# A change to a kernel

A Trainium2 kernel in Tile. Each change is traced through the code before it is run; then its result is given, and at the end why.

## The inputs

From the reference program:

~~~python
D_MODEL = 1024
BATCH = 1
SEQ = 2048
DEPTH = 1
CTX_LEN = 256
GRID_W = 64
M_HEADS = 4
M_DK = 128
M_DV = 128
M_QK = M_HEADS * M_DK
M_WIDTH = M_HEADS * M_DV
M_CHUNK = 128
CONV_K = 3
G_HEADS = 4
G_DK = 64
G_DV = 128
G_QK = G_HEADS * G_DK
G_WIDTH = G_HEADS * G_DV
G_RANK = 16
G_TAU = 16.0
G_CHUNK = 64
MIX_WIDTH = M_WIDTH + G_WIDTH
IN_COLS = 2 * M_QK + 2 * M_WIDTH + 4 * M_HEADS + 2 * G_QK + 2 * G_WIDTH + 2 * G_RANK
D_FF = ((8 * D_MODEL // 3 + 255) // 256) * 256
EPS = 1e-6
NEG = -1e30
kernel_name = "hymba_mlstm_gla_prefix_block"
_drawn_inputs = setup_inputs
def setup_inputs(seed: int = 0) -> dict:
    key = jax.random.key(seed)
    ks = jax.random.split(key, 24)
    f32 = jnp.float32
    D = D_MODEL
    def nrm(k, shape, s):
        return s * jax.random.normal(k, shape, f32)
    fb = jnp.linspace(3.0, 6.0, M_HEADS, dtype=f32)
    zb = jnp.zeros((M_HEADS,), f32)
    m_gate_base = jnp.concatenate([zb, fb, zb, fb])
    return {
        "x": nrm(ks[0], (BATCH, SEQ, D), 1.0),
        "c": nrm(ks[1], (BATCH, D), 1.0),
        "ctx": nrm(ks[2], (BATCH, CTX_LEN, D), 1.0),
        "c_ctx": nrm(ks[3], (D,), 1.0),
        "w_ada": nrm(ks[4], (DEPTH, D, 6 * D), 0.5 * D ** -0.5),
        "b_ada": nrm(ks[5], (DEPTH, 6 * D), 0.01),
        "g_mix": 1.0 + nrm(ks[6], (DEPTH, D), 0.02),
        "w_in": nrm(ks[7], (DEPTH, D, IN_COLS), D ** -0.5),
        "conv_w": nrm(ks[8], (DEPTH, CONV_K, CONV_K, 2 * M_QK), 1.0 / CONV_K),
        "m_gate_b": m_gate_base + nrm(ks[9], (DEPTH, 4 * M_HEADS), 0.1),
        "m_norm_g": 1.0 + nrm(ks[10], (DEPTH, M_WIDTH), 0.02),
        "g_gate_w": nrm(ks[11], (DEPTH, 2, G_RANK, G_QK), G_RANK ** -0.5),
        "g_gate_b": nrm(ks[12], (DEPTH, 2, G_QK), 0.01),
        "g_norm_g": 1.0 + nrm(ks[13], (DEPTH, G_WIDTH), 0.02),
        "w_out": nrm(ks[14], (DEPTH, MIX_WIDTH, D), MIX_WIDTH ** -0.5),
        "g_ffn": 1.0 + nrm(ks[15], (DEPTH, D), 0.02),
        "w_gu": nrm(ks[16], (DEPTH, D, 2 * D_FF), D ** -0.5),
        "w_down": nrm(ks[17], (DEPTH, D_FF, D), D_FF ** -0.5),
        "g_final": 1.0 + nrm(ks[18], (D,), 0.02),
    }
def setup_inputs(seed=0):
    import zlib
    import numpy as np
    out = dict(_drawn_inputs(seed))
    spreads = {}
    factors = {'ctx': 4.968,
     'c_ctx': 5.06,
     'b_ada': 4.703,
     'g_mix': 8.0,
     'm_norm_g': 64.0,
     'g_gate_w': 2.753,
     'g_gate_b': 64.0,
     'g_norm_g': 8.0,
     'g_ffn': 8.0,
     'g_final': 8.153,
     'conv_w': 5.372}
    for name, (base, spread) in spreads.items():
        noise = np.random.default_rng([zlib.crc32(name.encode()), seed]).standard_normal(out[name].shape)
        drawn = base * np.exp(spread * noise) if base else spread * noise
        out[name] = __import__('jax').numpy.asarray(drawn.astype(out[name].dtype))
    for name, factor in factors.items():
        out[name] = (out[name] * factor).astype(out[name].dtype)
    return out
~~~

## The kernel

This version passes the check below. Parts that the changes do not touch are left out, as marked.

~~~python
import math
from contextlib import ExitStack
import numpy as np
import concourse.bass as bass
import concourse.tile as tile
from concourse import mybir
from concourse._compat import with_exitstack
F32 = mybir.dt.float32
F32R = mybir.dt.float32r
BF16 = mybir.dt.bfloat16
U8 = mybir.dt.uint8
AF = mybir.ActivationFunctionType
ALU = mybir.AluOpType
P = 128
D = 1024
KT = 8
T = 2048
TCX = 256
NB = 4
BT = 512
HB = 256
NHB = 8
NH = 4
DFF = 2816
FT = 22
FPARTS = [2, 4, 4, 4, 4, 4]
NEG = -1e30
EPS = 1e-6
DKS = 128.0 ** -0.5
LEVELS = [64, 32, 16, 8, 4, 2, 1]
NG0, NG1, NM1, NG2, NM2 = 3, 2, 1, 1, 1
NGC, NMC = 1, 1
YB, YN = 1, 1
NZ = 1
LOFF = 50
STQ = dict(b='G', f='G', u='G')
BUFS = dict(gm=5, gla=11, glb=10, glu=4, mla=5, mlb=6, mlu=4, w=4, wr=2, mm=3, ps=5)
DBGP = False
TASKS, KEEP = [], []
C_BADA, C_GMIX, C_GFFN, C_GFIN, C_MN, C_GN, C_CONV, C_GGB, C_MGB, C_C, NPC = (
    0, 48, 56, 64, 72, 76, 80, 152, 156, 157, 173)
def unit_cols():
    r = np.arange
    u = {}
    for h in range(NH):
        u["q", h] = r(h * 128, h * 128 + 128)
        u["k", h] = r(512 + h * 128, 512 + h * 128 + 128)
        u["v", h] = r(1024 + h * 128, 1024 + h * 128 + 128)
        u["o", h] = r(1536 + h * 128, 1536 + h * 128 + 128)
        u["kq", h] = np.concatenate([r(2320 + h * 64, 2320 + h * 64 + 64), r(2064 + h * 64, 2064 + h * 64 + 64)])
        u["gv", h] = r(2576 + h * 128, 2576 + h * 128 + 128)
        u["gr", h] = r(3088 + h * 128, 3088 + h * 128 + 128)
    return u
UNIT_KEYS = [(n, h) for n in ("q", "k", "v", "o", "kq", "gv", "gr") for h in range(NH)]
UIDX = {k: i for i, k in enumerate(UNIT_KEYS)}
GATE_COLS = np.concatenate([np.arange(3600, 3632), np.arange(2048, 2052), np.arange(2056, 2060),
                            np.arange(2052, 2056), np.arange(2060, 2064)])
def pack(i):
    def units(w, cols):
        return np.ascontiguousarray(w[:, cols].reshape(KT, P, len(cols)).transpose(1, 0, 2))
    w_in = i["w_in"][0]
    uc = unit_cols()
    o = {}
    o["xT"] = i["x"][0].reshape(NB, BT, KT, P).transpose(0, 3, 2, 1)
    o["xtok"] = i["x"][0].reshape(NB, 4, P, D).transpose(0, 2, 1, 3)
    o["ctxT"] = i["ctx"][0].reshape(TCX, KT, P).transpose(2, 1, 0)
    o["win"] = np.stack([units(w_in, uc[k]) for k in UNIT_KEYS])
    o["wgate"] = units(w_in, GATE_COLS)
    o["wada0"] = i["w_ada"][0][:, :2 * D].reshape(KT, P, 2 * D)
    o["wada"] = np.stack([units(i["w_ada"][0], np.arange(u * P, u * P + P)) for u in range(16, 48)])
    o["wout"] = np.stack([units(i["w_out"][0], np.arange(u * P, u * P + P)) for u in range(KT)])
    o["wgu"] = np.stack([units(i["w_gu"][0], np.arange(P) + P * j + DFF * s) for j in range(FT) for s in range(2)])
    wd = []
    f0 = 0
    for n in FPARTS:
        blk = i["w_down"][0][f0 * P:(f0 + n) * P].reshape(n, P, KT, P)
        blk = blk.transpose(1, 2, 0, 3).reshape(P, n, KT, P).transpose(1, 0, 2, 3)
        wd.append(blk)
        f0 += n
    o["wdown"] = np.concatenate(wd)
    pc = np.zeros((P, NPC), np.float32)
    def col(c0, v):
        pc[:, c0:c0 + v.size // P] = v.reshape(-1, P).T
# ... lines 84 to 118 left out
IN_SHAPES = dict(
    xT=(NB, P, KT, BT), xtok=(NB, P, 4, D), ctxT=(P, KT, TCX), win=(28, P, KT, P), wgate=(P, KT, 48), wada0=(KT, P, 2 * D), wada=(32, P, KT, P),
    wout=(KT, P, KT, P), wgu=(2 * FT, P, KT, P), wdown=(FT, P, KT, P), pc=(P, NPC), w2=(33, NH, P),
    ident=(P, P), mneg=(P, 2, P), lmask=(P, len(LEVELS) * 128), rmask=(P, HB))
class Task:
    def __init__(self, gen, deps, prio):
        self.gen, self.deps, self.prio = gen, deps, prio
        self.done = self.tail = False
        self.wait = 0
@with_exitstack
def block_kernel(ctx: ExitStack, tc: tile.TileContext, I, out, dbg=None, upto=99):
    nc = tc.nc
    V, G, S, PE = nc.vector, nc.gpsimd, nc.scalar, nc.tensor
    ctx.enter_context(tc.manual_schedule(engines={mybir.EngineType.PE}))
    def dma(o, i, q=None):
        if LOFF and i.space == bass.MemoryType.DRAM:
            with tc.high_priority(LOFF if LOFF > 0 else None):
                return nc.sync.dma_start(o, i)
        if i.space != bass.MemoryType.DRAM:
            return {"S": nc.scalar, "G": nc.gpsimd, None: nc.sync}[STQ.get(q)].dma_start(o, i)
        return nc.sync.dma_start(o, i)
    const = ctx.enter_context(tc.tile_pool(name="const", bufs=1))
    act = ctx.enter_context(tc.tile_pool(name="act", bufs=1))
    wp = ctx.enter_context(tc.tile_pool(name="wp", bufs=BUFS["w"]))
    gen = ctx.enter_context(tc.tile_pool(name="gen", bufs=1))
    sm = ctx.enter_context(tc.tile_pool(name="sm", bufs=6))
    smd = ctx.enter_context(tc.tile_pool(name="smd", bufs=10))
    dr = ctx.enter_context(tc.tile_pool(name="dr", bufs=1, space=bass.MemoryType.DRAM))
    pmm = ctx.enter_context(tc.tile_pool(name="pmm", bufs=BUFS["mm"], space=bass.MemoryType.PSUM))
    pps = ctx.enter_context(tc.tile_pool(name="pps", bufs=BUFS["ps"], space=bass.MemoryType.PSUM))
    def ctile(shape, name, dt=F32, pool=const):
        return pool.tile(shape, dt, name=name)
    def alloc(tag, shape0):
        def f(shape=shape0, dt=F32):
            return gen.tile(list(shape), dt, name=tag, tag=tag, bufs=BUFS[tag])
        return f
    NOSYNC = mybir.DependencyInfo(mybir.DependencyClass.NoSync, mybir.DependencyReason.DATA)
    HS = (P, 2 * 129)
    M_ = alloc("gm", (P, BT))
    GA, GB, GU = alloc("gla", (P, HB)), alloc("glb", (P, HB)), alloc("glu", (P, HB))
    MA, MB, MU = alloc("mla", HS), alloc("mlb", HS), alloc("mlu", HS)
    def MM():
        return pmm.tile([P, BT], F32, name="mm")
    def PS(shape=(P, BT)):
        return pps.tile(list(shape), F32, name="ps")
    def small(n):
        return sm.tile([P, n], F32, name=f"sm{n}", tag=f"sm{n}")
    def dram(shape, name):
        return dr.tile(list(shape), F32, name=name)
    def loaded(name, shape, dt=F32, pool=const):
        t = ctile(shape, name, dt, pool)
        dma(t, I[name])
        return t
    def tb(b):
        return slice(b * BT, (b + 1) * BT)
    def hs_(b):
        return slice(b * HB, (b + 1) * HB)
    def cs(c):
        return slice(c * P, (c + 1) * P)
    pc = loaded("pc", [P, NPC])
    ident = loaded("ident", [P, P])
    def area(i, shape, dt=F32):
        return act.tile([P] + list(shape), dt, name=f"area{i}", tag=f"area{i}")
    def hpair(i, n=BT):
        ts = [area(2 * i + a, [4, 2, n], F32R) for a in range(2)]
        return [(ts[k // 4][:, k % 4, 0], ts[k // 4][:, k % 4, 1]) for k in range(KT)]
    first = []
    def dma_first(o, i):
        x = dma(o, i)
        if first:
            tc.add_manual_dep(x.ins, first[-1].ins.name, NOSYNC, reason="order of use")
        first.append(x)
    ctxv = area(4, [KT, TCX])
    ada = [area(i, [2, 2 * D]) for i in range(4)]
    for k in range(KT):
        dma_first(ada[k // 2][:, k % 2], I["wada0"][k])
        if k == 3:
            dma_first(ctxv, I["ctxT"])
    ones = ctile([P, P], "ones")
    G.memset(ones, 1.0)
    mhalf = ctile([P, 8], "mhalf")
    G.memset(mhalf, -0.5)
    cy = ctile([P, 16], "cy")
    ct = ctile([P, 16], "ct")
    V.tensor_scalar(cy, pc[:, C_C:C_C + 16], 0.5, None, ALU.mult)
    S.activation(ct, cy, AF.Tanh)
    csl = GU()[:, 0:KT * 32].rearrange("p (k c) -> p k c", c=32)
    G.memset(csl, 0.0)
    V.scalar_tensor_tensor(csl[:, :, 0:2], ct.rearrange("p (k c) -> p k c", c=2), 1.0,
                           cy.rearrange("p (k c) -> p k c", c=2), ALU.add, ALU.mult)
    cx1 = ctile([P, KT], "cx1")
    V.tensor_copy(cx1, csl[:, :, 0])
    convw = pc[:, C_CONV:C_CONV + 72]
    V.tensor_scalar(convw, convw, 0.5, None, ALU.mult)
    sgn = ctile([P, 1], "sgn")
    G.memset(sgn[0:64], 1.0 / 16)
    G.memset(sgn[64:128], -1.0 / 16)
    kqs = ctile([P, 1], "kqs")
    G.memset(kqs[0:64], 1.0)
    G.memset(kqs[64:128], 0.125)
# ... lines 219 to 248 left out
    d_mp = dram([2, P], "d_mp")
    zall = ctile([P, 2 * NZ, 2, 2, 64], "zall")
    zr = [zall[:, i] for i in range(2 * NZ)]
    def sq_acc(t, x, n, first):
        if first:
            S.activation(t[:, :n], x, AF.Square)
        else:
            q = PS()
            S.activation(q[:, :n], x, AF.Square)
            V.tensor_tensor(t[:, :n], t[:, :n], q[:, :n], ALU.add)
    def rstd(t, n, r):
        nj = n // P
        ps = PS()
        for j in range(nj):
            PE.matmul(ps[:, 2 * j:2 * j + 2], t[:, cs(j)], ones[:, 0:2], start=True, stop=True)
        V.tensor_scalar(r[:, :nj], ps[:, 0:2 * nj:2], 1.0 / D, EPS, ALU.mult, ALU.add)
        G.tensor_tensor(r[:, :nj], r[:, :nj], mhalf[:, :nj], ALU.pow)
    def diag(t, n, r):
        for j in range(n // P):
            V.tensor_scalar(t[:, cs(j)], ident, r[:, j:j + 1], None, ALU.mult)
    def rows_bc(t, n):
        bc = PS()
        PE.matmul(bc[:, :n], ones, t[:, :n], start=True, stop=True)
        return bc
    def modulate(k, x, t, n, bc, Ac, Bc, h):
        V.scalar_tensor_tensor(t, x, Ac[:, k:k + 1], bc[:, :n], ALU.mult, ALU.mult)
        S.activation(h[k][0], t, AF.Identity, bias=Bc[:, k:k + 1])
        if k % 2:
            S.activation(t, t, AF.Identity, bias=Bc[:, k:k + 1])
            G.tensor_tensor(h[k][1], t, h[k][0].bitcast(F32), ALU.subtract)
        else:
            V.scalar_tensor_tensor(h[k][1], t, Bc[:, k:k + 1], h[k][0].bitcast(F32), ALU.add, ALU.subtract)
    mrow = [MM(), MM(), MM(), PS()]
    ct_ = M_()
    rc_ = small(4)
    for k in range(KT):
# ... lines 285 to 292 left out
    bc_ctx = rows_bc(ct_, TCX)
    mrs = [M_() for _ in range(4)]
    for q in range(4):
        (S.copy if q % 2 else V.tensor_copy)(mrs[q][0:32], mrow[q][0:32])
    modc = ctile([P, 48, 2], "modc")
    mps = PS()
    for u in range(16):
        PE.matmul(mps[:, 2 * u:2 * u + 2], mrs[u // 4][0:32, cs(u % 4)], ident[0:32, 0:2], start=True, stop=True)
    V.tensor_tensor(modc[:, 0:16], mps[:, 0:32].rearrange("p (u c) -> p u c", c=2),
                    pc[:, C_BADA:C_BADA + 16, None].broadcast_to([P, 16, 2]), ALU.add)
    a1 = ctile([P, 2, KT], "a1")
    b1 = ctile([P, 2, KT], "b1")
    for c in range(2):
        V.scalar_tensor_tensor(a1[:, c], modc[:, 8:16, c], 1.0, pc[:, C_GMIX:C_GMIX + 8], ALU.add, ALU.mult)
# ... lines 307 to 311 left out
    KINDS = ("f", "n", "x", "b", "g", "m")
    queue = {k: [] for k in KINDS}
    active = {k: [] for k in KINDS}
    limit = {"f": 2, "n": 2, "x": 1, "b": 1, "g": NG0, "m": NM1}
    pend = [[], []]
    ada_todo, ada_left, ada_st = [], [32], []
    def add(kind, g, *deps, prio=0):
        t = Task(g, deps, prio)
        queue[kind].append(t)
        queue[kind].sort(key=lambda t: t.prio)
        return t
    def advance(t):
# ... lines 324 to 329 left out
            if v == "tail":
                t.tail, t.wait = True, 1
            elif v:
                t.wait = v - 1
        except StopIteration:
            t.done = True
            KEEP.append(t.gen)
        if DBGP:
            t.n = getattr(t, "n", 0) + 1
            TASKS.append((t.gen.__name__ + f".{t.n}", id(t.gen), a, nc.next_id()))
    def tasks_step():
        for kind in KINDS:
            act_ = active[kind]
            for t in list(act_):
                advance(t)
            act_[:] = [t for t in act_ if not t.done]
            for t in list(queue[kind]):
                if sum(not x.tail for x in act_) >= limit[kind]:
                    break
                if all(d.done for d in t.deps):
                    queue[kind].remove(t)
                    act_.append(t)
                    advance(t)
                    if t.done:
                        act_.remove(t)
    nstep, late, last = [0], [], [None]
    def after_step():
        old, pend[0], pend[1] = pend[0], pend[1], []
        for f in old:
            f()
        nstep[0] += 1
        for _ in range(2 if nstep[0] % 4 == 0 else 1):
            if ada_todo:
                ada_rest(ada_todo.pop(0))
        tasks_step()
        for f in late:
            f()
        late.clear()
    def dma_later(o, i):
        d = nc.sync.dma_start(o, i)
        if last[0]:
            tc.add_manual_dep(d.ins, last[0].ins.name, NOSYNC, reason="not before this step")
    def defer(f):
        pend[1].append(f)
    def need(ts):
        while pend[0] or pend[1] or not all(t.done for t in ts):
            after_step()
    def load_w(src, n=P):
        ws = []
        for a in range(2):
            r = wp.tile([P, 4, n], F32, name="wr", tag="wr", bufs=BUFS["wr"])
            dma(r, src[:, 4 * a:4 * a + 4])
            w = wp.tile([P, 2, 4, n], F32R, name="w", tag="w")
            S.copy(w[:, 0], r)
            for i in (0, 2):
                G.tensor_tensor(w[:, 1, i:i + 2], r[:, i:i + 2], w[:, 0, i:i + 2].bitcast(F32), ALU.subtract)
            ws.append(w)
        return ws
    def proj(w, h, n, m=P, mid=None):
        ps = MM()
        o = ps[0:m, 0:n]
        for k in range(KT):
            if mid and k == 4:
                mid()
            wk = w[k // 4]
            PE.matmul(o, wk[:, 0, k % 4], h[k][0], start=(k == 0), stop=False)
            PE.matmul(o, wk[:, 0, k % 4], h[k][1], start=False, stop=False)
            last[0] = PE.matmul(o, wk[:, 1, k % 4], h[k][0], start=False, stop=(k == KT - 1))
        return o
    units = []
    def unit(src, fn, *args, n=P, hold=1):
        units.append((src, n, fn, args, hold))
    def do(fn, *args):
        units.append((None, 0, fn, args, 0))
    def run_units():
        pre = {}
        for i, (src, n, fn, args, hold) in enumerate(units):
            if src is None:
                fn(*args)
                continue
            w = pre.pop(i) if i in pre else load_w(src, n)
            j = next((j for j in range(i + 1, len(units)) if units[j][0] is not None), None)
            m0 = nc.next_id() if DBGP else 0
            for step, _ in enumerate(fn(w, *args)):
                if DBGP:
                    TASKS.append((f"U_{fn.__name__}{[a for a in args if isinstance(a, (int, str))]}_{step}", i, m0, nc.next_id()))
                if step + 1 == hold and j is not None:
                    pre[j] = load_w(units[j][0], units[j][1])
                after_step()
                m0 = nc.next_id() if DBGP else 0
    def consts():
        for a in range(2):
            t = M_()[:, :448]
            dma(t, I["lmask"][:, 448 * a:448 * a + 448])
            G.tensor_copy(lmask[:, 448 * a:448 * a + 448], t)
        t = M_()[:, :2 * P].rearrange("p (d t) -> p d t", d=2)
        dma(t, I["mneg"])
        G.tensor_copy(mneg, t)
    def zero_z():
        for t in zr:
            G.memset(t[0:64, 0], 0.0)
            G.memset(t[64:128, 1], 0.0)
    mneg = ctile([P, 2, P], "mneg", BF16)
    lmask = ctile([P, len(LEVELS) * P], "lmask", U8)
    rmask = MU()[:, :HB]
    dma(rmask, I["rmask"])
# ... lines 436 to 440 left out
    HA = [0, 3, 2, 1]
    XA = [6, 5, 3]
    TA = [None, 7, 5, 3]
    hT, xraw = {}, {}
    ctx_over = [False]
    def hx(b):
        return hc if b == "c" else hT[b]
    def norm_x(b):
        r = rx[b]
        if b == 0:
            t = M_()
            for k in range(KT):
                sq_acc(t, xraw[b][:, k], BT, k == 0)
            yield 2
            rstd(t, BT, r)
        else:
# ... lines 457 to 465 left out
            yield
            while b > 1 and (ada_left[0] if b == 2 else not ctx_over[0]):
                yield
            t = M_()
        diag(t, BT, r)
        yield 1 if b else YN
        bc = rows_bc(t, BT)
        h = hpair(HA[b])
        for k in range(KT):
            if b == 3:
                if k == 4:
                    yield
                    bc = rows_bc(t, BT)
                x = M_()
                dma(x, I["xT"][b][:, k])
            else:
                x = xraw[b][:, k]
            modulate(k, x, x, BT, bc, a1[:, 0], b1[:, 0], h)
        hT[b] = h
    rx = [ctile([P, 4], f"rx{b}") for b in range(NB)]
    def load_x(b):
        xraw[b] = area(XA[b], [KT, BT])
        for a in range(2):
            dma_later(xraw[b][:, 4 * a:4 * a + 4], I["xT"][b][:, 4 * a:4 * a + 4])
    def bt_task(src, dst):
# ... lines 491 to 498 left out
        for h in range(NH):
            m = GA([P, HB])
            V.tensor_scalar(m, zs[h // 2][:, h % 2 * HB:h % 2 * HB + HB], 0.0, None, ALU.min)
            ms.append(m)
        for z in zs:
            S.activation(z, z, AF.Abs)
            last = S.activation(z, z, AF.Exp, scale=-1.0)
        for z in zs:
            ln = S.activation(z, z, AF.Ln, bias=1.0)
            tc.add_manual_dep(ln.ins, last.ins.name, NOSYNC, reason="one table load")
            last = ln
        for h in range(NH):
# ... lines 511 to 513 left out
            V.tensor_tensor_scan(o[64:128][:, ::-1], rmask[64:128], m[64:128][:, ::-1], 0.0, ALU.mult, ALU.subtract)
            dma(dst(h), o)
        yield 2
    def silu2(y, t, out_):
        S.activation(t, y, AF.Tanh)
        V.scalar_tensor_tensor(out_, t, 1.0, y, ALU.add, ALU.mult)
    def transposes(ps, src, n):
        for j in range(n // P):
            PE.transpose(ps[:, cs(j)], src[:, cs(j)], ident)
    def gla_e(kk, bt):
        e = GB([P, HB])
        ev = e.rearrange("p (c t) -> p c t", t=P)
        bv = bt.rearrange("p (c t) -> p c t", t=P)
        G.tensor_tensor(ev[0:64], bv[0:64, :, P - 1:P].broadcast_to([64, 2, P]), bv[0:64], ALU.subtract)
        G.tensor_tensor(ev[64:128], bv[64:128], bv[64:128, :, 0:1].broadcast_to([64, 2, P]), ALU.subtract)
        S.activation(e, e, AF.Exp, scale=1.0 / 16)
        V.tensor_tensor(e, e, kk, ALU.mult)
        dec = smd.tile([P, 2], F32, name="dec", tag="dec")
        S.activation(dec[0:64], bv[0:64, :, P - 1], AF.Exp, scale=1.0 / 16)
        S.activation(dec[64:128], bv[64:128, :, 0], AF.Exp, scale=-1.0 / 16)
        return e, dec
    def logsig(f, n):
        t = MB()
        S.activation(t[:, :n], f[:, :n], AF.Abs)
        S.activation(t[:, :n], t[:, :n], AF.Exp, scale=-1.0)
        S.activation(t[:, :n], t[:, :n], AF.Ln, bias=1.0)
        V.scalar_tensor_tensor(t[:, :n], f[:, :n], 0.0, t[:, :n], ALU.min, ALU.subtract)
        return t
    def scan2(o, i, n, op, init):
        on = ones[:, 0:1].broadcast_to([P, n])
        V.tensor_tensor_scan(o[0:64, :n], on[0:64], i[0:64, :n], init, ALU.mult, op)
        V.tensor_tensor_scan(o[64:128, :n][:, ::-1], on[64:128], i[64:128, :n][:, ::-1], init, ALU.mult, op)
    mctx = ctile([P, 1], "mctx")
    wsc = ctile([P, 2, 2, 4], "wsc")
    def ctx_gates():
        ic, fc = MA([P, TCX]), MA([P, TCX])
# ... lines 550 to 559 left out
        V.tensor_tensor(gcx, ic, bc_, ALU.subtract)
        gmx = ctile([P, 1], "gmx")
        V.tensor_reduce(gmx, gcx, mybir.AxisListType.X, ALU.max)
        V.tensor_tensor(mctx[0:64], gmx[0:64], bc_[0:64, TCX - 1:TCX], ALU.add)
# ... lines 564 to 567 left out
        ps = PS()
# ... lines 569 to 571 left out
    def ctx_state_g(h):
# ... lines 573 to 580 left out
        ps = PS()
        transposes(ps, e, TCX)
        kt = GB([P, TCX])
        S.copy(kt, ps[:, :TCX])
        yield
        ps = PS()
        for a in range(2):
            PE.matmul(ps[:, cs(a)], kt[:, cs(a)], gv[:, cs(a)], start=True, stop=True)
        s0 = GB([P, TCX])
        S.copy(s0, ps[:, 0:TCX])
        so = GB([P, P])
        V.scalar_tensor_tensor(so[0:64], s0[0:64, 0:P], dec[0:64, 1:2], s0[0:64, P:2 * P], ALU.mult, ALU.add)
# ... lines 593 to 596 left out
    def scaled_keys(ps, ws):
        kw = []
        for d in range(2):
            t = MB([P, HB])
            for c in range(2):
                S.activation(t[:, cs(c)], ps[:, cs(c)], AF.Copy, scale=ws(c, d))
            kw.append(t)
        return kw
    def ctx_state_m(h):
# ... lines 606 to 609 left out
        ps = PS()
        transposes(ps, kc, TCX)
        kw = scaled_keys(ps, lambda c, d: wsc[:, c, d, h:h + 1])
        yield
        ci = MB([P, 2, 129])
        ps = PS()
        for d in range(2):
            for a in range(2):
                PE.matmul(ps[:, 129 * d:129 * d + 129], kw[d][:, cs(a)], vt[:, a], start=(a == 0), stop=(a == 1))
        S.copy(ci.rearrange("p d e -> p (d e)"), ps[:, 0:258])
        dma(d_cf0[h], ci[:, 0])
        dma(d_cb[h, :, 15], ci[:, 1])
        yield
    gT = ctile([P, P], "gT")
# ... lines 624 to 626 left out
    def m_tables():
# ... lines 628 to 644 left out
        mlb = mt[:, 0:P]
        BR = mt[0:68, P:P + 32].rearrange("p (j c) -> p j c", c=16)
        mst = mt[0:68, P + 32:P + 49]
        mm = mt[0:68, P + 64:P + 96].rearrange("p (j c) -> p j c", c=16)
# ... lines 649 to 673 left out
        ps = PS()
# ... lines 675 to 686 left out
        def cf_tile(b):
            if b not in cfs:
                cfs[b] = MU([P, 2, 129])
            return cfs[b]
# ... lines 691 to 739 left out
    def state_g(h):
        sf, kk, bt, gv, e, kt, dec = {}, {}, {}, {}, {}, {}, {}
        def sf_tile(b):
            if b not in sf:
                sf[b] = GU([P, 2, P])
            return sf[b]
        dma(sf_tile(0)[0:64, 0], d_s0[h, 0:64])
        for i in range(NHB + 3):
# ... lines 748 to 754 left out
            if b >= 0:
                s = sf_tile(b)
                us = GB([P, HB])
                S.copy(us[64:128], ps[64:128, :HB])
                dma(d_us[h, :, 2 * b:2 * b + 2].rearrange("p c e -> p (c e)"), us[64:128], 'u')
                for c in range(2):
                    if 2 * b + c < 15:
# ... lines 762 to 765 left out
            if 0 <= b < NHB:
                kt[b] = GB([P, HB])
                S.copy(kt[b], ps[:, HB:2 * HB])
                gv[b] = GA([P, HB])
                dma(gv[b], d_gv[h, b])
            b = i - 1
            if 0 <= b < NHB:
                e[b], dec[b] = gla_e(kk[b], bt[b])
            while i < NHB and not tk["bt", i].done:
                yield
            if i < NHB:
# ... lines 777 to 796 left out
    def head_norm(hs, al):
        ss = small(2)
        junk = al([P, HB])
        for c in range(2):
            S.activation(junk[:, cs(c)], hs[:, cs(c)], AF.Square, accum_out=ss[:, c:c + 1])
        V.tensor_scalar(ss, ss, 1.0 / P, EPS, ALU.mult, ALU.add)
        G.tensor_tensor(ss, ss, mhalf[:, 0:2], ALU.pow)
        for c in range(2):
            S.activation(hs[:, cs(c)], hs[:, cs(c)], AF.Copy, scale=ss[:, c:c + 1])
        return junk
    def head_out(hs, junk, i, b):
        ps = PS()
        transposes(ps, hs, HB)
        S.activation(junk, ps[:, :HB], AF.Copy, scale=ncol[:, i:i + 1])
        dma(d_hn[i, :, hs_(b)], junk, 'h')
    def scan_m(h, b):
# ... lines 813 to 816 left out
        for d in range(2):
            r0 = d * 64 + h * 16 + 2 * b
            Dt, W = MB([P, HB]), MA([P, HB])
            dma(Dt.rearrange("p (c t) -> p c t", t=P), d_nm[None, r0:r0 + 2].broadcast_to([P, 2, P]))
            dma(W.rearrange("p (c t) -> p c t", t=P), d_wi[None, r0:r0 + 2].broadcast_to([P, 2, P]))
            G.tensor_tensor(Dt.rearrange("p (c t) -> p c t", t=P), Dt.rearrange("p (c t) -> p c t", t=P),
                            mneg[:, d:d + 1].broadcast_to([P, 2, P]), ALU.add)
            for c in range(2):
                S.activation(Dt[:, cs(c)], Dt[:, cs(c)], AF.Exp, bias=gT[:, r0 + c:r0 + c + 1])
            V.tensor_tensor(W, W, qT, ALU.mult)
            Ds.append(Dt)
            Ws.append(W)
        yield
        sps = PS()
# ... lines 831 to 833 left out
        for d in range(2):
            r0 = d * 64 + h * 16 + 2 * b
            C = MU([P, 2, 129])
            dma(C, (d_cf if d == 0 else d_cb)[h, :, 2 * b:2 * b + 2])
            Cs.append(C)
            V.scalar_tensor_tensor(Ds[d], sps[:, :HB], DKS, Ds[d], ALU.mult, ALU.mult)
        yield
        pvs = []
        for c in range(2):
            ps = PS()
            pv = ps[:, 0:258].rearrange("p (d e) -> p d e", d=2)
            for d in range(2):
                PE.matmul(pv[:, d], Ds[d][:, cs(c)], va[:, c], start=True, stop=False)
                PE.matmul(pv[:, d], Ws[d][:, cs(c)], Cs[d][:, c], start=False, stop=True)
            pvs.append(pv)
        hs = MB([P, HB])
        for c in range(2):
# ... lines 851 to 855 left out
            V.reciprocal(rc, rc)
            S.activation(hs[:, cs(c)], pv[:, 0, 0:P], AF.Copy, scale=rc[:, 0:1])
            V.scalar_tensor_tensor(hs[:, cs(c)], pv[:, 1, 0:P], rc[:, 1:2], hs[:, cs(c)], ALU.mult, ALU.add)
        junk = head_norm(hs, MB)
# ... lines 860 to 863 left out
    def gla_att(h, b, bt, QQ, KK):
        while not zfree:
            yield
        zp = zfree.pop()
        att = GB([P, HB])
        attv = att.rearrange("p (c t) -> p c t", t=P)
        def masked(li, ps):
            V.copy_predicated(attv, lmask[:, None, li * P:(li + 1) * P].broadcast_to([P, 2, P]),
                              ps.rearrange("p (c t) -> p c t", t=P))
        def make(li):
            hh = LEVELS[li]
            n = HB // (2 * hh)
            vw = lambda t: t.rearrange("p (n two h) -> p n two h", two=2, h=hh)
            e = GB([P, HB])
            ref = vw(bt)[:, :, 0, hh - 1:hh].broadcast_to([P, n, hh])
            G.tensor_tensor(vw(e)[:, :, 0], ref, vw(bt)[:, :, 0], ALU.subtract)
            G.tensor_tensor(vw(e)[:, :, 1], vw(bt)[:, :, 1], ref, ALU.subtract)
            S.activation(e, e, AF.Exp, scale=1.0 / 16)
            z = zr[zp[li % 2]].rearrange("p two c t -> p two (c t)").rearrange("p two (n h) -> p two n h", h=hh)
            V.tensor_tensor(z[0:64, 1], vw(e)[0:64, :, 1], vw(QQ)[0:64, :, 1], ALU.mult)
# ... lines 884 to 886 left out
        def level(m, ps):
            li, x, z = m
            hh = LEVELS[li]
            nn = P // (2 * hh)
            for c in range(2):
                rv = z[:, :, c * nn:(c + 1) * nn].rearrange("p two n h -> p n two h")
                PE.matmul(ps[:, cs(c)].rearrange("p (n two h) -> p n two h", two=2, h=hh), x[:, cs(c)], rv,
                          start=True, stop=True)
        made = [make(0), make(1)]
        yield 2
        for li in (2, 4, 6):
# ... lines 898 to 901 left out
            if li == 2:
                S.copy(att, halves[0])
                masked(0, halves[1])
            else:
# ... lines 906 to 909 left out
        ps = PS()
        level(made[0], ps[:, 0:HB])
        for c in range(2):
            PE.matmul(ps[:, HB + c * P:HB + c * P + P], KK[:, cs(c)], QQ[:, cs(c)], start=True, stop=True)
        zfree.append(zp)
        masked(5, ps[:, 0:HB])
        masked(6, ps[:, HB:2 * HB])
        return att
    def gla_in(h, b):
        KK, QQ, bt = GA([P, HB]), GA([P, HB]), GA([P, HB])
        dma(KK, d_kq[h, b, :, 0])
        dma(QQ, d_kq[h, b, :, 1])
        dma(bt, d_bt[h, :, hs_(b)])
        return KK, QQ, bt
    def gla_out(h, b, att, QQ, bt):
        ee = GB([P, HB])
        S.activation(ee, bt, AF.Exp, scale=sgn)
        V.tensor_tensor(ee, ee, QQ, ALU.mult)
        gv, st = GA([P, HB]), GU([P, HB])
        dma(gv, d_gv[h, b])
        dma(st.rearrange("p (c e) -> p c e", e=P), d_s[h, :, 2 * b:2 * b + 2])
        yield
        ops = PS()
        for c in range(2):
            PE.matmul(ops[:, cs(c)], att[:, cs(c)], gv[:, cs(c)], start=True, stop=False)
            PE.matmul(ops[:, cs(c)], ee[:, cs(c)], st[:, cs(c)], start=False, stop=True)
        hs = GB([P, HB])
        S.copy(hs, ops[:, :HB])
        junk = head_norm(hs, GB)
        yield "tail"
        head_out(hs, junk, 4 + h, b)
        yield
    def scan_ga(h, b):
        KK, QQ, bt = gla_in(h, b)
        att = yield from gla_att(h, b, bt, QQ, KK)
        dma(d_att[h, b], att, 'a')
        yield
    def scan_gb(h, b):
        QQ, bt, att = GA([P, HB]), GA([P, HB]), GB([P, HB])
        dma(QQ, d_kq[h, b, :, 1])
        dma(bt, d_bt[h, :, hs_(b)])
        dma(att, d_att[h, b])
        yield from gla_out(h, b, att, QQ, bt)
    def scan_g(h, b):
        KK, QQ, bt = gla_in(h, b)
        att = yield from gla_att(h, b, bt, QQ, KK)
        yield from gla_out(h, b, att, QQ, bt)
    def ada_rest(u):
        if not ada_st:
            ada_st.append(area(4, [4, KT, P]))
        st = ada_st[0][:, u % 4]
        dma_later(st, I["wada"][u - 16])
        G.tensor_tensor(st, st, cx1[:, :, None].broadcast_to([P, KT, P]), ALU.mult)
        G.tensor_tensor(st[:, 0:4], st[:, 0:4], st[:, 4:8], ALU.add)
        V.tensor_tensor(st[:, 0:2], st[:, 0:2], st[:, 2:4], ALU.add)
        V.tensor_tensor(st[:, 0], st[:, 0], st[:, 1], ALU.add)
        def fin():
            ps = PS()
            PE.matmul(ps[:, 0:2], st[:, 0], ones[:, 0:2], start=True, stop=True)
            V.tensor_scalar(modc[:, u], ps[:, 0:2], pc[:, C_BADA + u:C_BADA + u + 1], None, ALU.add)
            ada_left[0] -= 1
        defer(fin)
    def gate_rows(w, blocks):
        for b in blocks:
            n = TCX if b == "c" else BT
            z = proj(w, hx(b), n, 48)
            zs = M_()
            S.copy(zs[0:32, :n], z[0:32])
            S.activation(zs[32:48, :n], z[32:48], AF.Identity, bias=pc[32:48, C_MGB:C_MGB + 1])
            dma(d_zgc if b == "c" else d_zg[:, tb(b)], zs[32:48, :n])
            dma(d_glrc if b == "c" else d_glr[:, tb(b)], zs[0:32, :n])
            yield
    def tok_unit(w, kind, h, blocks):
        for b in blocks:
            n = TCX if b == "c" else BT
            z = proj(w, hx(b), n)
            t = M_()
            S.copy(t[:, :n], z)
            def fin(b=b, n=n, t=t):
                o = M_([P, 4 * 129])
                ps = PS()
                transposes(ps, t, n)
                if kind == "v":
                    nch = n // P
                    tv = o[:, 0:nch * 129].rearrange("p (c e) -> p c e", e=129)
                    S.copy(tv[:, :, 0:P], ps[:, :n].rearrange("p (c e) -> p c e", e=P))
                    G.memset(tv[:, :, P:P + 1], 1.0)
                    if b == "c":
                        dma(d_vc[h], o[:, :258])
                    else:
                        dma(d_v[h, 2 * b:2 * b + 2].rearrange("n p e -> p n e"), o.rearrange("p (n e) -> p n e", n=2))
                else:
                    S.copy(o[:, :n], ps[:, :n])
                    if b == "c":
                        dma(d_gvc[h], o[:, :n])
                    else:
                        dma(d_gv[h, 2 * b:2 * b + 2].rearrange("n p e -> p n e"),
                            o[:, :n].rearrange("p (n e) -> p n e", n=2))
            defer(fin)
            if (kind, h, b) == ("v", NH - 1, "c"):
                ctx_over[0] = True
            yield
    def k_ctx(w, h):
        z = proj(w, hc, TCX)
        t = M_()
        u, y = t[:, :TCX], t[:, TCX:2 * TCX]
        S.copy(u, z)
        cwc = lambda j: convw[:, (4 + h) * 9 + j:(4 + h) * 9 + j + 1]
        V.tensor_scalar(y, u, cwc(4), None, ALU.mult)
        V.scalar_tensor_tensor(y[:, 1:TCX], u[:, 0:TCX - 1], cwc(3), y[:, 1:TCX], ALU.mult, ALU.add)
        V.scalar_tensor_tensor(y[:, 0:TCX - 1], u[:, 1:TCX], cwc(5), y[:, 0:TCX - 1], ALU.mult, ALU.add)
        silu2(y, u, u)
        dma(d_kc[h], u)
        yield
    def conv_unit(w, kind, h):
        ci = h if kind == "q" else 4 + h
        dst = d_qT if kind == "q" else d_kT
        grid = lambda t: t.rearrange("p (r c) -> p r c", c=64)
        us, ys = {}, {}
        def tap(o, i, dy, dx):
            c0, c1 = max(0, 1 - dx), min(64, 65 - dx)
            o = o[:, :, c0:c1]
            cc = ci * 9 + dy * 3 + dx
            V.scalar_tensor_tensor(o, i[:, :, c0 + dx - 1:c1 + dx - 1], convw[:, cc:cc + 1], o, ALU.mult, ALU.add)
        def close(b):
            silu2(ys[b], us[b], us[b])
            dma(dst[h, :, tb(b)], us[b], 'c')
        def taps(b):
            u, y = grid(us[b]), grid(ys[b])
            if b > 0:
                for dx in range(3):
                    tap(grid(ys[b - 1])[:, 7:8], u[:, 0:1], 2, dx)
                for dx in range(3):
                    tap(y[:, 0:1], grid(us[b - 1])[:, 7:8], 0, dx)
                close(b - 1)
            for dx in range(3):
                tap(y[:, 1:8], u[:, 0:7], 0, dx)
            for dx in (0, 2):
                tap(y, u, 1, dx)
            for dx in range(3):
                tap(y[:, 0:7], u[:, 1:8], 2, dx)
            if b == NB - 1:
                close(b)
        for b in range(NB):
            z = proj(w, hx(b), BT)
            us[b], ys[b] = M_(), M_()
            S.copy(us[b], z)
            S.activation(ys[b], z, AF.Copy, scale=convw[:, ci * 9 + 4:ci * 9 + 5])
            late.append(lambda b=b: taps(b))
            yield
    def kq_unit(w, h, blocks):
        for b in blocks:
            n = TCX if b == "c" else BT
            z = proj(w, hx(b), n)
            kq = M_()
            if b == "c":
                S.copy(kq[0:64, :n], z[0:64])
                dma(d_kqc[h], kq[0:64, :n])
            else:
                S.activation(kq, z, AF.Copy, scale=kqs)
                for i in range(2):
                    for j in range(2):
                        dma(d_kq[h, 2 * b:2 * b + 2, 64 * i:64 * i + 64, j].rearrange("n p t -> p n t"),
                            kq[64 * j:64 * j + 64].rearrange("p (n t) -> p n t", n=2), 'k')
            yield
    def gate_unit(w, kind, h, blocks):
        i = h if kind == "o" else 4 + h
        for b in blocks:
            z = proj(w, hx(b), BT)
            t = M_()
            S.activation(t, z, AF.Tanh, scale=0.5)
            if kind == "gr":
                V.scalar_tensor_tensor(t, t, 1.0, z, ALU.add, ALU.mult)
            dma(d_o[i, :, tb(b)], t, 'o')
            yield
    a2 = ctile([P, KT], "a2")
    b2 = ctile([P, KT], "b2")
    tk = {}
    def win(name, h):
        return I["win"][UIDX[name, h]]
    def put(key, kind, g, *deps, prio=0):
        tk[key] = add(kind, g, *[tk[d] for d in deps], prio=prio)
    def bt_add(bs):
        for b in bs:
            put(("bt", b), "b", bt_task(d_glr[:, hs_(b)], lambda h, b=b: d_bt[h, :, hs_(b)]))
    def after_ctx_gates():
        put("btc", "b", bt_task(d_glrc, lambda h: d_btc[h]))
        put("cg", "m", ctx_gates())
    def prev(n, h):
        return [(n, h - 1)] if h else []
    load_x(0)
    unit(I["wgate"], gate_rows, ["c"], n=48)
    do(lambda: add("n", norm_x(0)))
    do(after_ctx_gates)
    unit(win("k", 0), k_ctx, 0)
    do(load_x, 1)
    unit(win("k", 1), k_ctx, 1)
    do(lambda: add("n", norm_x(1)))
    unit(win("k", 2), k_ctx, 2)
    do(load_x, 2)
    unit(win("k", 3), k_ctx, 3)
    PA = ["c", 0, 1]
    for h in range(NH):
        unit(win("kq", h), kq_unit, h, PA)
        if h == 0:
            do(lambda: add("n", norm_x(2)))
            do(lambda: add("n", norm_x(3)))
            do(ada_todo.extend, range(16, 48))
        if h == 0:
# ... lines 1119 to 1121 left out
            do(consts)
        do(lambda h=h: [put(("ga", h, b), "g", scan_ga(h, b), ("bt", b), prio=2 + b // 2) for b in range(4)])
        unit(win("gv", h), tok_unit, "gv", h, PA)
        if h == 3:
            do(lambda: [put(("xg", j), "g", ctx_state_g(j), "btc") for j in range(NH)])
    for h in range(NH):
        unit(win("v", h), tok_unit, "v", h, PA)
        do(lambda h=h: put(("xm", h), "m", ctx_state_m(h), "cg"))
    def ada_finish():
        for u in ada_todo:
            ada_rest(u)
        ada_todo.clear()
        need([])
        V.scalar_tensor_tensor(a2, modc[:, 32:40, 0], 1.0, pc[:, C_GFFN:C_GFFN + 8], ALU.add, ALU.mult)
        V.tensor_copy(b2, modc[:, 24:32, 0])
    def set_limits(g, m):
        limit["g"], limit["m"] = g, m
    def scans_g(hs, bs):
        for b in bs:
            for h in hs:
                put(("g", h, b), "g", scan_g(h, b), ("sg", h), prio=4 + b // 2)
    def scans_m(hs, bs):
        for b in bs:
            for h in hs:
                put(("m", h, b), "m", scan_m(h, b), ("sm", h), prio=4 + b // 2)
# ... lines 1147 to 1149 left out
    do(bt_add, range(4, 8))
    do(lambda: put("mt", "m", m_tables(), "cg", prio=-1))
    for h in range(NH):
        unit(win("v", h), tok_unit, "v", h, [2, 3])
        unit(win("k", h), conv_unit, "k", h)
        do(lambda h=h: put(("sm", h), "m", state_m(h), ("xm", h), "mt", *prev("sm", h)))
        unit(win("kq", h), kq_unit, h, [2, 3])
        unit(win("gv", h), tok_unit, "gv", h, [2, 3])
        do(lambda h=h: put(("sg", h), "g", state_g(h), ("xg", h), *prev("sg", h)))
        do(lambda h=h: [put(("g", h, b), "g", scan_gb(h, b), ("sg", h), ("ga", h, b), prio=1) for b in range(4)])
        unit(win("q", h), conv_unit, "q", h)
        do(scans_m, [h], range(4))
# ... lines 1162 to 1164 left out
    for bs in ([0, 1], [2, 3]):
        for n in ("o", "gr"):
            for h in range(NH):
                unit(win(n, h), gate_unit, n, h, bs)
        do(lambda bs=bs: [mix_part(b) for b in bs if b < 2])
    hv = {}
    def mix(b):
        j = b % 2
        if j not in hv:
            hv[j] = hpair(3 * j)
        for i in range(KT):
            if i and i % 2 == 0:
                yield
            hn, g = M_(), M_()
            dma(hn, d_hn[i, :, tb(b)])
            dma(g, d_o[i, :, tb(b)])
            if i < 4:
                V.scalar_tensor_tensor(hn, g, 1.0, hn, ALU.add, ALU.mult)
            else:
                G.tensor_tensor(hn, g, hn, ALU.mult)
            S.copy(hv[j][i][0], hn)
            (G if i % 2 else V).tensor_tensor(hv[j][i][1], hn, hv[j][i][0].bitcast(F32), ALU.subtract)
    def mix_part(b):
        put(("mix", b), "x", mix(b), *[(n, h, bb) for n in "gm" for h in range(NH) for bb in (2 * b, 2 * b + 1)])
    def norm_h(t, r, xs, h):
        rstd(t, BT, r)
        diag(t, BT, r)
        yield
        bc = rows_bc(t, BT)
        for k in range(KT):
            modulate(k, xs[:, k], M_(), BT, bc, a2, b2, h)
    def out_unit(w, d, b, x1s, acc):
        if d == 0:
            x1s[b % 2] = area((4 if b > 1 else 2) + b % 2, [KT, BT])
        x1 = x1s[b % 2]
        xt = M_()
        dma(xt, I["xT"][b][:, d])
        z = proj(w, hv[b % 2], BT)
        if d == 0:
            acc.append(M_())
        V.scalar_tensor_tensor(x1[:, d], z, modc[:, 16 + d, 0:1], xt, ALU.mult, ALU.add)
        sq_acc(acc[0], x1[:, d], BT, d == 0)
        if d == KT - 1 and b % 2:
            acc.append(norm_h(acc[0], small(4), x1, hv[1]))
        yield
    def swiglu_in(z, t):
        S.activation(t, z, AF.Tanh, scale=0.5)
        V.scalar_tensor_tensor(t, t, 1.0, z, ALU.add, ALU.mult)
    def swiglu_out(z, t, f):
        V.scalar_tensor_tensor(t, t, 0.5, z, ALU.mult, ALU.mult)
        S.copy(f[:, 0], t)
        V.tensor_tensor(f[:, 1], t, f[:, 0].bitcast(F32), ALU.subtract)
    def gu_a(w, ts):
        for j in range(2):
            z = proj(w, hv[j], BT)
            t = M_()
            swiglu_in(z, t)
            ts.append(t)
            yield
    def gu_first(w, src, ff, b, acc):
        wg = load_w(src)
        ff.append(area((2 if b > 1 else 4), [2, 2, 2, BT], F32R))
        for j in range(2):
            z = proj(w, hv[j], BT, mid=None if j else lambda: next(acc[1]))
            if j == 0:
                next(acc[1], None)
            t = M_()
            swiglu_in(z, t)
            yield
            z = proj(wg, hv[j], BT)
            swiglu_out(z, t, ff[0][:, 0, j])
            yield
    def gu_g(w, ts, ff, f, b):
        if f // 2 == len(ff):
            ff.append(area((2 if b > 1 else 4) + 1, [2, 2, 2, BT], F32R))
        for j in range(2):
            z = proj(w, hv[j], BT)
            swiglu_out(z, ts[j], ff[f // 2][:, f % 2, j])
            yield
    def down_unit(w, u, n, ff, x1, accs, pr):
        dn = KT // n
        for j in range(2):
            if accs and u == 0:
                accs[j].append(M_())
            for dd in range(dn):
                d = u * dn + dd
# ... lines 1251 to 1260 left out
                if accs:
                    sq_acc(accs[j][0], x, BT, d == 0)
                    if d == KT - 1:
                        put(("fin", pr[j]), "f", final(accs[j], x1[j], pr[j]))
                    if pr[0] and u == n - 1 and dd < dn - 1:
                        yield
            yield
    def final(t, xs, b):
# ... lines 1269 to 1274 left out
        bc = rows_bc(t, BT)
        bs = M_()
        S.copy(bs, bc)
        for k in range(KT):
            t = xs[:, k]
            g = pc[:, C_GFIN + k:C_GFIN + k + 1]
            if k % 3 == 2:
                S.activation(t, t, AF.Copy, scale=g)
                G.tensor_tensor(t, t, bs, ALU.mult)
            else:
# ... lines 1285 to 1288 left out
    def sweep2(pr):
        x1, ff = {}, []
        for j, b in enumerate(pr):
# ... lines 1292 to 1294 left out
            if j == 0:
                do(lambda acc=acc: add("n", norm_h(acc[0], small(4), x1[0], hv[0])))
                do(lambda: need([tk["mix", pr[1]]]))
        f0 = 0
        accs = [[], []]
        for pi, n in enumerate(FPARTS):
            for f in range(n):
                if pi == 0 and f == 0:
                    if pr[0]:
                        do(lambda: need([tk["fin", 0]]))
                    unit(I["wgu"][0], gu_first, I["wgu"][1], ff, pr[1], acc, hold=3)
                    continue
# ... lines 1307 to 1316 left out
    def info(s):
        if DBGP:
            print("left", s, len(queue["g"]), len(queue["m"]), len(ada_todo))
# ... lines 1320 to 1329 left out
    while any(queue[k] or active[k] for k in KINDS):
# ... lines 1331 to 1335 left out
def kernel(**inputs):
# ... lines 1337 to 1340 left out
    I = {k: nc.dram_tensor(f"in_{k}_dram", v.shape, mybir.dt.from_np(v.dtype), kind="ExternalInput").ap()
         for k, v in arrays.items()}
    out = nc.dram_tensor("out_0_dram", (NB, KT, P, BT), F32, kind="ExternalOutput").ap()
# ... lines 1344 to 1349 left out
~~~

## The check

Each version is built for the chip and then run in the instruction-level simulator with its race detector on. The run must end, and the outputs must be finite and agree with the reference within bounds. A version can fail by a data race, a semaphore race, a deadlock, NaN or inf, wrong values, a read of memory that it has not written, or a refusal by the build. The simulator fills memory that was never written with NaN and refuses most reads of bytes that still belong to an earlier tile. Tile gives a tile its slot at its first write; tiles of one tag take their slots in the order in which the code first writes them, while other ready work may be reordered; a deadlock over slots is found when the kernel is built. The race detector takes semaphore waits and drains, with what follows from them, as order. Queue order serves between TensorE's matmuls and transposes, except in the row-tile case below; on another engine it does not order a compute instruction's write after an earlier compute instruction's read, whatever the distance. It also counts as data races, when nothing orders them, two engines on one PSUM bank and 32-partition quadrant, reads included; two matmuls from different row tiles of one tiling mode into one bank and quadrant; and two Pool instructions in which different Q7 cores both read or both write the same 16 partitions, the cores being counted from each operand's start partition. A wait on an engine's compute instruction covers its earlier compute instructions. Most reads of SBUF or PSUM bytes last written under another tensor's name are refused, padding included.

## Change 1, to the kernel above

~~~diff
--- before.py
+++ after.py
@@ -372,7 +372,7 @@
     def defer(f):
         pend[1].append(f)
     def need(ts):
-        while pend[0] or pend[1] or not all(t.done for t in ts):
+        while pend[0] or pend[1] or late or not all(t.done for t in ts):
             after_step()
     def load_w(src, n=P):
         ws = []
@@ -968,7 +968,7 @@
             PE.matmul(ps[:, 0:2], st[:, 0], ones[:, 0:2], start=True, stop=True)
             V.tensor_scalar(modc[:, u], ps[:, 0:2], pc[:, C_BADA + u:C_BADA + u + 1], None, ALU.add)
             ada_left[0] -= 1
-        defer(fin)
+        defer(lambda: defer(fin))
     def gate_rows(w, blocks):
         for b in blocks:
             n = TCX if b == "c" else BT
@@ -1021,41 +1021,40 @@
         silu2(y, u, u)
         dma(d_kc[h], u)
         yield
+    carry = ctile([P, 2, 2, 64], "carry")
     def conv_unit(w, kind, h):
         ci = h if kind == "q" else 4 + h
         dst = d_qT if kind == "q" else d_kT
-        grid = lambda t: t.rearrange("p (r c) -> p r c", c=64)
-        us, ys = {}, {}
         def tap(o, i, dy, dx):
             c0, c1 = max(0, 1 - dx), min(64, 65 - dx)
             o = o[:, :, c0:c1]
             cc = ci * 9 + dy * 3 + dx
             V.scalar_tensor_tensor(o, i[:, :, c0 + dx - 1:c1 + dx - 1], convw[:, cc:cc + 1], o, ALU.mult, ALU.add)
-        def close(b):
-            silu2(ys[b], us[b], us[b])
-            dma(dst[h, :, tb(b)], us[b], 'c')
-        def taps(b):
-            u, y = grid(us[b]), grid(ys[b])
-            if b > 0:
-                for dx in range(3):
-                    tap(grid(ys[b - 1])[:, 7:8], u[:, 0:1], 2, dx)
-                for dx in range(3):
-                    tap(y[:, 0:1], grid(us[b - 1])[:, 7:8], 0, dx)
-                close(b - 1)
+        def taps(b, u, y):
+            j0, j1 = (0 if b else 1), (8 if b < NB - 1 else 9)
+            if b:
+                G.tensor_copy(u[:, 0], carry[:, b % 2, 0])
+                G.tensor_copy(y[:, 0], carry[:, b % 2, 1])
+            for dx in (0, 2):
+                tap(y[:, 1:9], u[:, 1:9], 1, dx)
             for dx in range(3):
-                tap(y[:, 1:8], u[:, 0:7], 0, dx)
-            for dx in (0, 2):
-                tap(y, u, 1, dx)
+                tap(y[:, j0 + 1:9], u[:, j0:8], 0, dx)
+            if b < NB - 1:
+                G.tensor_copy(carry[:, 1 - b % 2, 0], u[:, 8])
+                G.tensor_copy(carry[:, 1 - b % 2, 1], y[:, 8])
             for dx in range(3):
-                tap(y[:, 0:7], u[:, 1:8], 2, dx)
-            if b == NB - 1:
-                close(b)
+                tap(y[:, j0:8], u[:, j0 + 1:9], 2, dx)
+            o = u[:, j0:j1]
+            silu2(y[:, j0:j1], o, o)
+            r0 = 64 * (8 * b - 1)
+            dma(dst[h, :, r0 + 64 * j0:r0 + 64 * j1], o.rearrange("p r c -> p (r c)"), "c")
         for b in range(NB):
             z = proj(w, hx(b), BT)
-            us[b], ys[b] = M_(), M_()
-            S.copy(us[b], z)
-            S.activation(ys[b], z, AF.Copy, scale=convw[:, ci * 9 + 4:ci * 9 + 5])
-            late.append(lambda b=b: taps(b))
+            u, y = [M_([P, 9 * 64]).rearrange("p (r c) -> p r c", c=64) for _ in range(2)]
+            zv = z.rearrange("p (r c) -> p r c", c=64)
+            S.copy(u[:, 1:9], zv)
+            S.activation(y[:, 1:9], zv, AF.Copy, scale=convw[:, ci * 9 + 4:ci * 9 + 5])
+            late.append(lambda b=b, u=u, y=y: taps(b, u, y))
             yield
     def kq_unit(w, h, blocks):
         for b in blocks:
~~~

### Trace

1. Diff inventory, in order.
 - `need`: the loop condition gains `or late`. It touches no buffer.
 - `ada_rest`: `defer(fin)` becomes `defer(lambda: defer(fin))`. This moves the emission of `fin`, which reads `st[:, 0]` (a slice of the `area4` tile, index `u % 4`) and writes a PSUM `ps` tile, `modc[:, u]` and `ada_left`.
 - `carry`: a new const tile, [128, 2, 2, 64] F32, 1024 B per partition.
 - `conv_unit`: `us`/`ys` dicts go. `u` and `y` become `gm` tiles of 9 rows of 64 (2304 B). Border rows travel through `carry`, written and read by Pool copies. The store to `dst` covers rows `8b-1+j0` to `8b-1+j1`.

2. `need`. Can the loop spin for ever on `late`? `after_step` ends with `for f in late: f()` and `late.clear()`, so `late` is empty after each pass, and the printed closures put into it (`taps`) append nothing to it. That closes it.

3. `ada_rest`, the timing of `fin`. `after_step` begins `old, pend[0], pend[1] = pend[0], pend[1], []`, runs `old`, adds one to `nstep[0]`, and then calls `ada_rest` once, or twice when `nstep[0] % 4 == 0`.
 - Old code: `ada_rest(u)` at step s appends to `pend[1]`. Step s+1 moves it to `pend[0]`. Step s+2 runs it, before that step's own `ada_rest`.
 - New code: step s+2 runs the lambda, which appends `fin` to the fresh `pend[1]`. Step s+3 moves it. Step s+4 runs `fin`, again before that step's `ada_rest`.

4. Question: is slot `u % 4` still holding unit u when `fin(u)` is emitted? `st = ada_st[0][:, u % 4]` has four slots in one tile, so u and u+4 share bytes. Calls made in steps s to s+3 precede `fin(u)`.
 - Any four consecutive steps contain exactly one multiple of 4, hence five `ada_rest` calls while `ada_todo` is full.
 - First trip, say u=16 at step s with s % 4 = 1: s issues 16, s+1 issues 17, s+2 issues 18, s+3 (a multiple of 4) issues 19 and 20. At s+4 `fin(16)` is emitted. Unit 20 has slot 20 % 4 = 0, the same as 16.
 - Other phases: with s % 4 = 2, steps give 16, 17, then 18 and 19, then 20. With s % 4 = 3: 16, then 17 and 18, 19, 20. With s % 4 = 0 and u first: 16 and 17, 18, 19, 20. In every phase unit 20 comes before `fin(16)`.
 - Only the second unit of a double step is spared: after u, three more calls follow, up to u+3.
 - Old code: steps s and s+1 hold at most three calls, so u+4 could not come before `fin(u)`.

5. Does dependency tracking save it? Dependencies follow program order of accesses. `dma_later(st, I["wada"][u - 16])` for unit 20 and its four products and sums are emitted before `PE.matmul(ps[:, 0:2], st[:, 0], ones[:, 0:2], ...)` of `fin(16)`. The matmul is therefore ordered after unit 20's last write, and it reads unit 20's sums. It is the same tile and properly ordered, so neither a race nor a stale-tile refusal arises, and the bytes are finite.
 - `V.tensor_scalar(modc[:, u], ps[:, 0:2], pc[:, C_BADA + u:...])` then writes column 16 with unit 20's product plus bias 16.

6. Middle trip, u=30 as first or sole unit of its step: units 30 to 34 are emitted before `fin(30)`, and 34 % 4 = 30 % 4 = 2, so column 30 takes unit 34's sums. Last trip: units 44 to 47 have no successor in `range(16, 48)`, so they stay right if no later use comes. Leftovers go through `for u in ada_todo: ada_rest(u)` in `ada_finish`, which can only add more overwrites before the pending `fin`s.
 - So about four in five of columns 16 to 43 hold another unit's modulation.

7. Where those columns go: `modc[:, 16 + d, 0:1]` gates the mixer output in `out_unit`; `modc[:, 32:40, 0]` makes `a2`, and `modc[:, 24:32, 0]` makes `b2`. `w_ada` is drawn independently per column with scale 0.5·D^-0.5, so a swapped column differs from the right one by about its own size. That reaches the output far beyond rounding.

8. Could `fin` also run after `area4` is handed on? Part of `norm_x` is left out, but the printed `while b > 1 and (ada_left[0] if b == 2 ...)` waits for `ada_left`, which falls only inside `fin`. `need([])` runs until both `pend` lists are empty, and the nested defer refills `pend[1]` in the same pass, so nothing is dropped. That place holds.

9. `conv_unit`, indices. b=0: `j0, j1 = 1, 8`, so row 0 of `u` and `y` is neither written nor read. The dy=0 tap writes `y[:, 2:9]` from `u[:, 1:8]`; the dy=2 tap writes `y[:, 1:8]` from `u[:, 2:9]`. The store covers -64+64=0 to -64+512=448. b=1: row 0 comes from `carry`, the store covers 448 to 960. b=3: `j1 = 9`, r0=1472, the store covers 1472 to 2048. The four stores tile 2048 exactly.
 - `carry` is written at index `1 - b % 2` and read at the next block's `b % 2`: 1 for b=0 then b=1, 0 for b=1 then b=2. Row 8 of `y` is saved after the dy=1 and dy=0 taps and before dy=2, which the next block adds to `y[:, 0]`. `u[:, 8]` is saved before `silu2` overwrites rows `j0:j1`. The values are right.

10. Engines and slots. The Pool copies touch SBUF only. Every tile is tracked by name, so Tile supplies the waits between Pool, Vector and Scalar. Each block now holds two `gm` tiles instead of up to four across blocks, which eases slot pressure.

11. Space. `gm` rises from 5 x 2064 to 5 x 2304, +1200 B; `carry` adds 1024 B: +2224 B. Printed tiles before the change: areas 131072, `w` 16384, `wr` 4096, `gen` 10320+11264+10240+4096+5160+6192+4128 = 51400, const and small about 6800, together about 209750 of about 212,800. After it about 211980. Const tiles in left-out lines and padding are unseen, so the total cannot be formed and a refusal stays possible but unshown.

12. Weighing. The conv rewrite holds. The slot overwrite of steps 4 to 6 is certain on every schedule, since it is fixed by emission order. Space is a lesser risk because it rests on unseen lines. The forecast is finite but wrong outputs.

Verdict before the run: it gives wrong values (chance of passing: 3 in 100).

### Result

The version was refused by the build.

~~~text
ValueError: Not enough space for pool "gen" with 51.71875 kb per partition, max_allocated=0 in MemoryType.SB. There was 50.71875 kb per partition left
  Pool allocated at kernel.py:143
  line 1344, in kernel: block_kernel(tc, I, out)
~~~

## Trying a fix

The message says that pool "gen" needs 51.71875 kb, 52960 bytes, while 50.71875 kb, 51936 bytes, was left: 1024 short. With sizes padded to 32 bytes, `gm` takes 5 x 2304, `gla`, `glb` and `glu` take 25 x 1024, and `mla`, `mlb` and `mlu` take 15 x 1056, which gives 52960. The nine-row `M_([P, 9 * 64])` added 1120 bytes over 5 x 2080, and the const `carry` took 1024 more. A repair has to return both, since `sm` and `smd` may still need the former spare. Eight-row tiles with border rows handled in a `gm` slot do that without cutting any `BUFS` count. Steps 4 to 6 also found the fault hidden behind this one: `defer(lambda: defer(fin))` outlives the four slots of `ada_st`. `area4` has no fifth slot, so that line goes back.

~~~diff
--- before.py
+++ after.py
@@ -969,5 +969,5 @@
             V.tensor_scalar(modc[:, u], ps[:, 0:2], pc[:, C_BADA + u:C_BADA + u + 1], None, ALU.add)
             ada_left[0] -= 1
-        defer(lambda: defer(fin))
+        defer(fin)
     def gate_rows(w, blocks):
         for b in blocks:
@@ -1022,6 +1022,6 @@
         dma(d_kc[h], u)
         yield
-    carry = ctile([P, 2, 2, 64], "carry")
     def conv_unit(w, kind, h):
+        carry = M_([P, 2, 2, 64])
         ci = h if kind == "q" else 4 + h
         dst = d_qT if kind == "q" else d_kT
@@ -1032,27 +1032,32 @@
             V.scalar_tensor_tensor(o, i[:, :, c0 + dx - 1:c1 + dx - 1], convw[:, cc:cc + 1], o, ALU.mult, ALU.add)
         def taps(b, u, y):
-            j0, j1 = (0 if b else 1), (8 if b < NB - 1 else 9)
+            j1 = 7 if b < NB - 1 else 8
+            r0 = 64 * 8 * b
             if b:
-                G.tensor_copy(u[:, 0], carry[:, b % 2, 0])
-                G.tensor_copy(y[:, 0], carry[:, b % 2, 1])
+                pu, py = carry[:, b % 2, 0:1], carry[:, b % 2, 1:2]
+                for dx in range(3):
+                    tap(py, u[:, 0:1], 2, dx)
+                for dx in range(3):
+                    tap(y[:, 0:1], pu, 0, dx)
+                silu2(py, pu, pu)
+                dma(dst[h, :, r0 - 64:r0], carry[:, b % 2, 0], "c")
             for dx in (0, 2):
-                tap(y[:, 1:9], u[:, 1:9], 1, dx)
+                tap(y, u, 1, dx)
             for dx in range(3):
-                tap(y[:, j0 + 1:9], u[:, j0:8], 0, dx)
+                tap(y[:, 1:8], u[:, 0:7], 0, dx)
             if b < NB - 1:
-                G.tensor_copy(carry[:, 1 - b % 2, 0], u[:, 8])
-                G.tensor_copy(carry[:, 1 - b % 2, 1], y[:, 8])
+                G.tensor_copy(carry[:, 1 - b % 2, 0], u[:, 7])
+                G.tensor_copy(carry[:, 1 - b % 2, 1], y[:, 7])
             for dx in range(3):
-                tap(y[:, j0:8], u[:, j0 + 1:9], 2, dx)
-            o = u[:, j0:j1]
-            silu2(y[:, j0:j1], o, o)
-            r0 = 64 * (8 * b - 1)
-            dma(dst[h, :, r0 + 64 * j0:r0 + 64 * j1], o.rearrange("p r c -> p (r c)"), "c")
+                tap(y[:, 0:7], u[:, 1:8], 2, dx)
+            o = u[:, 0:j1]
+            silu2(y[:, 0:j1], o, o)
+            dma(dst[h, :, r0:r0 + 64 * j1], o.rearrange("p r c -> p (r c)"), "c")
         for b in range(NB):
             z = proj(w, hx(b), BT)
-            u, y = [M_([P, 9 * 64]).rearrange("p (r c) -> p r c", c=64) for _ in range(2)]
+            u, y = [M_().rearrange("p (r c) -> p r c", c=64) for _ in range(2)]
             zv = z.rearrange("p (r c) -> p r c", c=64)
-            S.copy(u[:, 1:9], zv)
-            S.activation(y[:, 1:9], zv, AF.Copy, scale=convw[:, ci * 9 + 4:ci * 9 + 5])
+            S.copy(u, zv)
+            S.activation(y, zv, AF.Copy, scale=convw[:, ci * 9 + 4:ci * 9 + 5])
             late.append(lambda b=b, u=u, y=y: taps(b, u, y))
             yield
~~~

"gen" falls back to 51840 bytes and const loses `carry`, so the total equals that of the passing kernel. The restored `defer(fin)` runs before unit u+4 reuses its slot. The new risk is slot pressure: `carry` lives in a `gm` slot across the blocks, but with `u` and `y` that makes three tiles where the passing kernel held four. The four main stores and three border-row stores tile 2048 columns exactly. A pass is likely. Chance of passing: 89 in 100.

The patched version passed the check.

The build takes the patched version and the check passes; it was not run on a chip. The patch cures the shortage for the check. "A repair has to return both" goes too far: cutting a `BUFS` count would return bytes too, and the 1024 bytes of the message are what "gen" alone was short. Given up are the two-step delay of `fin` and one joint store per block, since each border row now has its own. No run tested the `defer(fin)` hunk alone.

## Why change 1 failed

A tag's slots all take the size of its largest tile, rounded up to 32 B per partition, so one wider tile is paid for `bufs` times. The rule comes from the pool's tag and padding rules, and it reproduces the message's figure to the byte.

Before the change the largest `gm` tile was `M_([P, 4 * 129])`, 2064 B rounded to 2080, and no const `carry` existed. `gen` then fitted as 51840 B. Whether `sm` and `smd`, opened after `gen`, are already counted in what was left is not shown.

On a chip. The build refuses this version, so no program exists and nothing reaches a chip.

The trace in hindsight. Step 11 failed. It came within about 1 KiB of about 208 KiB by its own sum, yet closed with "the total cannot be formed", using rounded figures and no 32 B padding. Growth is 1120 + 1024 = 2144, not 2224 B, since the old `gm` slot was already 2080; `gen` before was 51840, not 51400.

With padding, the printed tiles sum to 131072 + 16384 + 4096 + 51840, plus 7488 for the printed `const`, `sm` and `smd` tiles: 210880. Adding 2144 gives 213024, about 200 B over about 212,800 (the Trainium skill's page on SBUF gives about 208 KiB usable) before any left-out tile is counted. Step 12 then ranked a fault of values above a refusal at build, which is met first.

Step 10 is not at fault: it speaks of slots only, and the bytes of the wider slots are counted, without padding, in step 11. Steps 3 to 7, the `area4` overwrite under `defer(lambda: defer(fin))`, agree with the code, but no run reached them; the patched version has `defer(fin)` again and lacks that fault.

To carry over. When a change widens the largest tile of a tag or adds a const tile near the SBUF limit, sum the printed tiles in bytes, padded to 32 B and multiplied by `bufs`, before weighing faults of values. A printed sum already over the limit decides the case whatever is left out.
